# A change to a kernel

A Trainium2 kernel in raw Bass. Each change is traced through the code before it is run; then its result is given, and at the end why.

## The inputs

From the reference program:

~~~python
D_MODEL = 1024
BATCH = 1
SEQ = 256
DEPTH = 2
MIX_WIDTH = D_MODEL // 2
N_BRANCH = 3
A_HEAD_DIM = 64
A_HEADS = MIX_WIDTH // A_HEAD_DIM
A_WIDTH = A_HEADS * A_HEAD_DIM
A_RANK_W = 64
A_RANK_A = 64
A_RANK_G = 128
A_GN_EPS = 64e-5
B_KEY_DIM = 128
B_VAL_DIM = 128
B_HEADS = MIX_WIDTH // B_VAL_DIM
B_WIDTH = B_HEADS * B_VAL_DIM
B_CHUNK = 64
C_HEAD_DIM = 64
C_HEADS = MIX_WIDTH // C_HEAD_DIM
C_KV_HEADS = 2
C_WIDTH = C_HEADS * C_HEAD_DIM
IDX_HEADS = 4
IDX_DIM = C_HEAD_DIM
TOPK_MAX = 256
Q_BLOCK = 128
ROPE_THETA = 10000.0
D_FF = 2816
CONV_WIDTH = 3
NORM_EPS = 1e-6
A_COLS = 3 * A_WIDTH + A_RANK_W + A_RANK_A + A_RANK_G
B_COLS = 4 * B_WIDTH
C_COLS = C_WIDTH + 2 * C_KV_HEADS * C_HEAD_DIM + IDX_HEADS * IDX_DIM + IDX_DIM + IDX_HEADS
GATE_COLS = N_BRANCH * D_MODEL
IN_COLS = A_COLS + B_COLS + C_COLS + GATE_COLS
F32 = jnp.float32
FOX_HEADS = 8
FOX_HEAD_DIM = 64
MLA_HEADS = 8
MLA_Q_RANK = 256
MLA_KV_RANK = 128
MLA_NOPE_DIM = 64
MLA_ROPE_DIM = 32
def setup_inputs(seed=0):
    out = dict(first_inputs(seed))
    for name, value in second_inputs(seed + 1).items():
        if name != "x":
            out[name + "_2"] = value
    return out
def setup_inputs(seed=0):
    import zlib
    import numpy as np
    out = dict(_drawn_inputs(seed))
    spreads = {}
    factors = {'a_gn_g': 3.747,
     'a_gn_b': 3.289,
     'b_gn_g': 3.392,
     'b_gate_2': 2.734,
     'mla_q_norm_2': 4.513}
    for name, (base, spread) in spreads.items():
        noise = np.random.default_rng([zlib.crc32(name.encode()), seed]).standard_normal(out[name].shape)
        drawn = base * np.exp(spread * noise) if base else spread * noise
        out[name] = jnp.asarray(drawn.astype(out[name].dtype))
    for name, factor in factors.items():
        out[name] = (out[name] * factor).astype(out[name].dtype)
    return out
~~~

## The kernel

This version passes the check below. Parts that the changes do not touch are left out, as marked.

~~~python
from contextlib import ExitStack
import numpy as np
import concourse.bass as bass
from concourse import mybir
F32 = mybir.dt.float32
I32 = mybir.dt.int32
ALU = mybir.AluOpType
ACT = mybir.ActivationFunctionType
AX_X = mybir.AxisListType.X
P = 128
T = 256
NBLK = T // P
D = 1024
KT = D // P
DEPTH = 2
D_FF = 2816
MIX = 512
MT_ = MIX // P
HEADS = 8
HD = 64
# ... lines 21 to 24 left out
LEVELS = (1, 2, 4, 8, 16, 32, 64)
# ... lines 26 to 29 left out
GN_EPS = 64e-5
KAPPA = float(np.exp(-0.5))
W_SCALE = 256.0
# ... lines 33 to 35 left out
PART_X = 1.0 / (W_SCALE * X_SCALE)
# ... lines 37 to 49 left out
    at, out = 0, {}
# ... lines 51 to 62 left out
FFN_JOBS = [PAIR] * 22 + [ROWS] * 11
# ... lines 64 to 68 left out
GATES_AT1 = 21
# ... lines 70 to 109 left out
    def __init__(self, nc):
        self.nc, self.by_name, self.stack = nc, {}, ExitStack()
# ... lines 112 to 120 left out
def linker(eng, sig, own):
    count = {}
    def say(ins, name):
        count[name] = count.get(name, 0) + 1
        ins.then_inc(sig(name), 1)
        eng.wait_ge(sig(name), count[name])
    def link(ins):
        say(ins, own)
    def need(name, n=1):
        eng.wait_ge(sig(name), n)
    return link, say, need
class Memory:
    def __init__(self, nc, ctx):
        def sb(name, shape, dt=F32):
            return ctx.enter_context(nc.sbuf_tensor(name, shape, dt))
        self.ring = sb("weight_ring", [P, RING, SLOT])
        self.w_high = sb("weights_high", [P, RING, SLOT], F16)
        self.w_low = sb("weights_low", [P, RING, SLOT], F16)
        self.proj = sb("projected", [P, P_TILES, T])
        self.scratch = sb("scratch", [P, 64 * 256])
        self.h = sb("residual", [P, KT, T])
        self.u_high = sb("normed_high", [P, KT, T], F16)
        self.u_low = sb("normed_low", [P, KT, T], F16)
        self.y = sb("branch_out", [P, 3 * MT_, T])
        self.par = sb("parameters", [P, N_PAR])
        self.small_w = sb("small_weights", [P, 2560])
        self.const = sb("constants", [P, N_CONST])
        self.mla_cos = sb("mla_cos", [P, T])
        self.mla_sin = sb("mla_sin", [P, T])
        self.ps = ctx.enter_context(nc.psum_tensor("banks", [P, 8, 512], F32))
        self.gates = self.scratch[:, 40 * 256:64 * 256].rearrange("p (a t) -> p a t", t=T)
        self.beside_gates = self.scratch[:, 0:40 * 256]
    def c(self, name, width=P):
        return self.const[:, CC[name]:CC[name] + width]
class Cutter:
    def __init__(self, buffer):
        self.buffer, self.at = buffer, 0
# ... lines 158 to 167 left out
class Stream:
    def __init__(self, mem, dram, jobs, full):
        self.mem, self.dram, self.jobs, self.full = mem, dram, jobs, full
# ... lines 171 to 185 left out
    def high(self, act, nc, sig, g, used):
# ... lines 187 to 189 left out
        nc.scalar.activation(self.part(self.mem.w_high, g), self.part(self.mem.ring, g), ACT.Copy,
                             scale=W_SCALE).then_inc(sig("highs"), 1)
# ... lines 192 to 199 left out
        at = slice(k * n + c0, k * n + c0 + m)
# ... lines 201 to 206 left out
def split(nc, act, dve, sig, x, high, low, scale, name, n):
    if act is not None:
        nc.scalar.activation(high, x, ACT.Copy, scale=scale).then_inc(sig(name + "_high"), 1)
# ... lines 210 to 213 left out
def flat(ap):
    return ap.rearrange("p a t -> p (a t)")
class Norm:
    def __init__(self, mem, cut, gain):
        self.mem, self.gain = mem, gain
        self.sq, self.rstd, self.u = cut(KT, T), cut(T), cut(KT, T)
    def squares(self, nc, link, say, need):
        V, h, sq = nc.vector, self.mem.h, self.sq
        link(V.tensor_tensor(sq[:, 0:4, :], h[:, 0:4, :], h[:, 0:4, :], ALU.mult))
        need("upper_squares", 1)
        link(V.tensor_tensor(sq[:, 0:4, :], sq[:, 0:4, :], sq[:, 4:8, :], ALU.add))
        link(V.tensor_tensor(sq[:, 0:2, :], sq[:, 0:2, :], sq[:, 2:4, :], ALU.add))
        say(V.tensor_tensor(sq[:, 0, :], sq[:, 0, :], sq[:, 1, :], ALU.add), "squares")
# ... lines 227 to 229 left out
    def sum(self, pe, sig):
        pe.wait_ge(sig("squares"), 1)
# ... lines 232 to 237 left out
    def root(self, act, nc, sig, say):
        act.wait_ge(sig("mean_square"), 1)
        say(nc.scalar.activation(self.rstd, self.rstd, ACT.Sqrt), "root")
    def scale(self, dve, nc, sig, link, say, out=None):
        dve.wait_ge(sig("root"), 1)
        link(nc.vector.reciprocal(self.rstd, self.rstd))
        dst = self.u if out is None else out
        for k in range(KT):
            gain = self.mem.par[:, self.gain + k:self.gain + k + 1]
            say(nc.vector.scalar_tensor_tensor(out=dst[:, k, :], in0=self.mem.h[:, k, :],
                                               scalar=gain, in1=self.rstd, op0=ALU.mult,
                                               op1=ALU.mult), "normed")
            if out is None and k:
                self.pair(nc, sig, k - 1, dve=dve)
        if out is None:
            self.pair(nc, sig, KT - 1, dve=dve)
    def pair(self, nc, sig, k, act=None, dve=None):
        mem = self.mem
        split(nc, act, dve, sig, self.u[:, k, :], mem.u_high[:, k, :], mem.u_low[:, k, :],
              X_SCALE, "u", k + 1)
    def highs(self, act, nc, sig):
        for k in range(KT):
            act.wait_ge(sig("normed"), k + 1)
            self.pair(nc, sig, k, act=act)
def project_stage(nc, mem, sig, stream, layer, groups, first, gain, loads, beside):
    norm = Norm(mem, Cutter(mem.scratch), gain)
# ... lines 264 to 269 left out
    with nc.Block() as block:
# ... lines 271 to 296 left out
        def _(act):
# ... lines 298 to 306 left out
            for i, grp in enumerate(groups):
# ... lines 308 to 312 left out
                ins.then_inc(sig("bank_free"), 1)
# ... lines 314 to 322 left out
            def need(name, n=1):
                pe.wait_ge(sig(name), n)
# ... lines 325 to 347 left out
class Gates:
    def __init__(self, mem, stream, layer, first, a, b, banks, plan, first_banks=()):
        self.mem, self.stream, self.layer = mem, stream, layer
        self.jobs = list(range(a, b))
        tiles, self.first = 2 * len(self.jobs), first
        self.banks = (first_banks + banks * tiles)[:tiles]
        assert sum(plan) == 2 * len(self.jobs)
        self.slots = [range(sum(plan[:k]), sum(plan[:k + 1])) for k in range(len(plan))]
# ... lines 356 to 359 left out
    def high(self, act, nc, sig, n):
# ... lines 361 to 363 left out
        nc.scalar.activation(raw, raw, ACT.Copy, scale=W_SCALE).then_inc(sig("scaled"), 1)
# ... lines 365 to 375 left out
    def tensor(self, pe, sig, slot):
        mem = self.mem
        for i in self.slots[slot] if slot < len(self.slots) else ():
            n = i // 2
            if i % 2 == 0:
                pe.wait_ge(sig("lows"), n + 1)
            before = [t for t in range(i) if self.banks[t] == self.banks[i]]
            if before:
                pe.wait_ge(sig("gates_out"), before[-1] + 1)
            for k in range(KT):
                mm = product(pe, self.bank(i),
                             self.stream.weight(self.first + self.jobs[n], k, i % 2 * P, P),
                             mem.u_high[:, k, :], mem.u_low[:, k, :], k == 0, k == KT - 1)
            mm.then_inc(sig("gate_done"), 1)
    def out(self, act, nc, sig, i):
        act.wait_ge(sig("gate_done"), i + 1)
        nc.scalar.activation(self.mem.gates[:, 2 * self.jobs[0] + i, :], self.bank(i), ACT.Copy,
                             scale=PART_X).then_inc(sig("gates_out"), 1)
# ... lines 394 to 396 left out
    def scalar(self, act, nc, sig, slot):
        for i in self.slots[slot] if slot < len(self.slots) else ():
            if i:
                self.out(act, nc, sig, i - 1)
            if i % 2 == 0 and i // 2 + 2 < len(self.jobs):
                self.high(act, nc, sig, i // 2 + 2)
    def end(self, act, nc, sig):
        self.out(act, nc, sig, 2 * len(self.jobs) - 1)
def merge_stage(nc, mem, sig, stream, layer, first, bias):
    y_pair = mem.proj[:, 0:3 * MT_, :].bitcast(F16)
    m_pair = mem.proj[:, 3 * MT_:3 * MT_ + KT, :].bitcast(F16)
    cut = Cutter(mem.beside_gates)
# ... lines 409 to 414 left out
    def open_gates(act, br):
        gates = mem.gates[:, KT * br:KT * (br + 1), :]
# ... lines 417 to 423 left out
        ins.then_inc(sig("gates_open"), 1)
# ... lines 425 to 514 left out
def ffn_stage(nc, mem, sig, stream, layer, first, gain, conv, factor, loads=()):
    cut = Cutter(mem.scratch)
    norm = Norm(mem, cut, gain)
    RB = 3
# ... lines 519 to 529 left out
    with nc.Block() as block:
# ... lines 531 to 539 left out
        def _(act):
# ... lines 541 to 547 left out
            for j in range(PAIRS):
# ... lines 549 to 551 left out
                if conv:
# ... lines 553 to 558 left out
                    ins.then_inc(sig("tap_now"), 1)
# ... lines 560 to 563 left out
                else:
                    say(nc.scalar.activation(sg[:, j % RB, :], half(j, 0), ACT.Sigmoid,
                                             scale=PART_X), "gate_sigmoid")
# ... lines 567 to 573 left out
        def _(dve):
# ... lines 575 to 586 left out
            for j in range(PAIRS):
                if conv:
                    need("tap_now", j + 1)
                    for lag in (1, 2):
                        for n in range(2):
                            col = (2 - lag) * 44 + j + 22 * n
                            ins = nc.vector.scalar_tensor_tensor(
# ... lines 594 to 602 left out
                    s, gate, val = sg[:, j % RB, :], c[:, j % RB, 0, :], c[:, j % RB, 1, :]
# ... lines 604 to 651 left out
def final_norm_stage(nc, mem, sig, gain, store=None):
    norm = Norm(mem, Cutter(mem.scratch), gain)
    with nc.Block() as block:
# ... lines 655 to 668 left out
        if store is not None:
            @block.sync
            def _(sp):
                sp.wait_ge(sig("normed"), KT)
# ... lines 673 to 675 left out
class Solver:
    def __init__(self, mem, mt, t, tt, x, c):
        self.mem, self.mt, self.t, self.tt, self.x, self.c = mem, mt, t, tt, x, c
    def pool(self, pool, nc, sig, n):
        mem, LV = self.mem, len(LEVELS)
        pool.wait_ge(sig("mt_ready"), n + 1)
        for lv in range(LV):
            c = self.x if lv == 0 else self.c
            if lv > 1:
                pool.wait_ge(sig("c_used"), n * LV + lv)
            mask = mem.c("levels", LV * P)[:, lv * P:(lv + 1) * P]
            for g in range(2):
                hs = slice(4 * g, 4 * g + 4)
# ... lines 689 to 695 stand in the diff
            mm = pe.transpose(mem.ps[:, h // 4, (h % 4) * P:(h % 4 + 1) * P], self.x[:, h, :],
                              mem.c("ident"))
        mm.then_inc(sig("c_used"), 1)
        pe.wait_ge(sig("masked"), n + 1)
        for lv in range(1, LV):
            pe.wait_ge(sig("c_ready"), 2 * (n * LV + lv + 1))
            for g in range(2):
                pe.wait_ge(sig("t_ready"), 2 * (n * (LV) + lv - 1) + g + 1)
# ... lines 704 to 707 left out
            for g in range(2):
                pe.wait_ge(sig("x_ready"), 2 * (n * (LV - 1) + lv - 1) + g + 1)
                for h in range(4 * g, 4 * g + 4):
                    at = slice((h % 4) * P, (h % 4 + 1) * P)
                    mm = pe.matmul(mem.ps[:, 2 + g, at], self.x[:, h, :], self.tt[:, h, :],
                                   start=True, stop=True)
                    if lv < LV - 1:
# ... lines 715 to 721 stand in the diff
                if g == 0:
                    act.wait_ge(sig("x_summed"), n * (LV - 1) + lv)
                else:
# ... lines 725 to 731 stand in the diff
            return buffer[:, 4 * g:4 * g + 4, :]
        def bank(b):
            return mem.ps[:, b, :].rearrange("p (h t) -> p h t", h=4)
        dve.wait_ge(sig("c_used"), n * LV + 1)
        for g in range(2):
            link(nc.vector.tensor_tensor(four(self.t, g), bank(g), eye, ALU.add))
            say(nc.vector.tensor_tensor(four(self.tt, g), four(self.x, g), eye, ALU.add), "t_ready")
        for lv in range(1, LV):
            for g in range(2):
                dve.wait_ge(sig("growth_summed"), 2 * (n * (LV - 1) + lv - 1) + g + 1)
                if lv < LV - 1:
                    link(nc.vector.tensor_tensor(four(self.t, g), four(self.t, g), bank(4 + g),
# ... lines 744 to 749 stand in the diff
        cut = Cutter(mem.scratch)
        self.z = z = [cut(MT_, T) for _ in range(8)]
        self.ar = cut(MT_, 4, 2, HD)
# ... lines 753 to 758 stand in the diff
        self.mixed = cut.buffer[:, 0:14 * T].rearrange("p (a t) -> p a t", a=14)
        self.vector = {9: [self.shift_low_rank], 10: [self.shift], 11: [self.keys_squared],
                       13: [self.decays_summed], 14: [self.decays_centred],
                       15: [self.keys_guarded, self.keys_mixed], 16: [self.bonus_products],
                       17: [self.keys_unit], 18: [self.bonus_values, self.operands_near],
                       19: [self.operands_far], 20: [self.operands_state], "end": []}
        self.scalar = {8: [self.low_rank_in], 10: [self.gates_of_a], 13: [self.exps],
                       14: [self.keys_root], "end": []}
        self.tensor = {9: [self.low_rank_up], 11: [self.keys_sum], 15: [self.bonus_sum], "end": []}
    def two(self, b):
        return self.mem.ps[:, b:b + 2, :].rearrange("p a (b t) -> p (a b) t", t=T)
    def col(self, name, i):
        return self.mem.par[:, C1[name] + i:C1[name] + i + 1]
# ... lines 772 to 775 left out
        V, mixed, a_all = self.nc.vector, self.mixed, self.mem.proj[:, 0:14, :]
# ... lines 777 to 780 left out
    def shift(self, link, say, need, tiles=tuple(range(12))):
# ... lines 782 to 787 left out
        V, z = self.nc.vector, self.z
# ... lines 789 to 795 left out
        V, z = self.nc.vector, self.z
# ... lines 797 to 801 left out
        V, z = self.nc.vector, self.z
# ... lines 803 to 806 left out
    def decays_centred(self, link, say, need):
        V, z, mids, b1 = self.nc.vector, self.z, self.mids, slice(P, T)
# ... lines 809 to 818 left out
        V, z, one_ka = self.nc.vector, self.z, self.one_ka
# ... lines 820 to 827 left out
        V = self.nc.vector
# ... lines 829 to 834 left out
        say(self.nc.vector.tensor_tensor(self.bonus, self.two(4), self.p_v, ALU.mult), "bonus")
    def operands_near(self, link, say, need):
        V, z, ar, q64 = self.nc.vector, self.z, self.ar, self.q64
        need("exps", 7)
        link(V.scalar_tensor_tensor(out=ar.rearrange("p a q r t -> p (a q) r t")[:, :, 0, :],
                                    in0=q64(z[2]), scalar=-1.0, in1=q64(z[6]),
                                    op0=ALU.mult, op1=ALU.mult))
# ... lines 842 to 846 left out
        V = self.nc.vector
# ... lines 848 to 852 left out
    def operands_state(self, link, say, need):
        V, z, p_r, p_k = self.nc.vector, self.z, self.p_r, self.p_k
        b0, b1 = slice(0, P), slice(P, T)
# ... lines 856 to 858 left out
        link(V.scalar_tensor_tensor(out=p_k[:, :, b1], in0=z[2][:, :, b1], scalar=-1.0,
                                    in1=z[4][:, :, b1], op0=ALU.mult, op1=ALU.mult))
    def low_rank_in(self, link, say, need):
        need("shifted", 2)
        A, wa, gd = self.nc.scalar.activation, self.wa, self.gd
        link(A(wa[0:HD, :], wa[0:HD, :], ACT.Tanh))
        say(A(gd, gd, ACT.Sigmoid), "low_rank_ready")
    def gates_of_a(self, link, say, need):
        need("shifted", 14)
        need("up_summed", 3)
        A = self.nc.scalar.activation
# ... lines 870 to 879 left out
    def exps(self, link, say, need):
        A, z, b0, b1 = self.nc.scalar.activation, self.z, slice(0, P), slice(P, T)
        need("sums_centred", 1)
        say(A(flat(z[6]), flat(z[6]), ACT.Exp, scale=-KAPPA), "exps")
        say(A(flat(z[7]), flat(z[5]), ACT.Exp, scale=-KAPPA), "exps")
        say(A(flat(z[5]), flat(z[5]), ACT.Exp, scale=KAPPA), "exps")
# ... lines 886 to 902 left out
    def head_sums(self, pe, b, src, name):
        for i in range(2):
            mm = pe.matmul(self.mem.ps[:, b + i, :], self.mem.c("bones"),
                           flat(src[:, 2 * i:2 * i + 2, :]), start=True, stop=True)
        mm.then_inc(self.sig(name), 1)
    def keys_sum(self, pe, need):
        need("decay_sigmoid", 4)
        need("kk_squares", 1)
        self.head_sums(pe, 2, self.bt, "kk_sum")
    def bonus_sum(self, pe, need):
        need("a_sigmoid", 4)
        need("rk", 4)
        self.head_sums(pe, 4, self.kt, "bonus_sum")
def rwkv_stage(nc, mem, sig, rwkv, gates):
    z, ar, bt, kt, btp, ktp = rwkv.z, rwkv.ar, rwkv.bt, rwkv.kt, rwkv.btp, rwkv.ktp
# ... lines 918 to 929 stand in the diff
        @block.sync
        def _(sp):
            gates.sync(sp, sig)
        @block.vector
# ... lines 934 to 939 stand in the diff
            say(V.tensor_copy(kh_t, ps[:, 7, :]), "by_token")
            for n in range(NBLK):
                for kind, (seen_a, seen_r) in enumerate(((mt, qb), (ak, qk))):
                    for i, j in enumerate(BANK_ORDER):
                        need("pairs_summed", n * 8 + kind * 4 + i + 1)
                        src = ps[:, 4 * kind + j, :].rearrange("p (h q r t) -> p h q r t", h=2, q=2, r=2)
                        for r, (dst, mask) in enumerate(((seen_a, "strict"), (seen_r, "incl"))):
                            m = mem.c(mask).rearrange("p (q t) -> p q t", q=2).unsqueeze(1)
                            ins = V.tensor_tensor(
                                dst[:, 2 * j:2 * j + 2, :].rearrange("p h (q t) -> p h q t", q=2),
                                src[:, :, :, r, :], m.to_broadcast([P, 2, 2, HD]), ALU.mult)
                            if (kind, j, r) == (1, 3, 1):
                                say(ins, "masked")
                            elif (kind, j, r) == (0, 3, 0):
# ... lines 954 to 996 stand in the diff
            for n in range(NBLK):
                solver.pool(pool, nc, sig, n)
            gates.lows(pool, nc, sig)
        @block.tensor
        def _(pe):
            def need(name, n=1):
                pe.wait_ge(sig(name), n)
            for i in range(MT_):
                for n in range(NBLK):
                    pe.transpose(ps[:, 4 + n, i * P:(i + 1) * P], p_v[:, i, n * P:(n + 1) * P],
                                 mem.c("ident"))
# ... lines 1008 to 1011 left out
            def of_head(by_token, s, n=0):
                at = n * MIX + (2 * (s % 4) + s // 4) * HD
                return by_token[:, at:at + HD]
            def v_t(n, s):
                return of_head(flat(p_v), s, n)
            for n in range(NBLK):
                if n:
                    need("state", 1)
                for kind, (near, far) in enumerate(((bt, btp), (kt, ktp))):
                    for h in HEAD_ORDER:
                        o = ps[:, 4 * kind + h // 2, (h % 2) * T:(h % 2 + 1) * T]
                        for q, left in enumerate((near, far)):
                            mm = pe.matmul(o[:, q * P:(q + 1) * P],
                                           left[hp(h), h % 4, n * P:(n + 1) * P],
                                           ar[hp(h), h % 4, 2 * n + q, :, :].rearrange("p r t -> p (r t)"),
# ... lines 1027 to 1033 stand in the diff
                    if n:
                        mm = pe.matmul(o, p_k[hp(h), h % 4, b1], state[hp(h), h % 4, :],
                                       start=False, stop=True)
                mm.then_inc(sig("rhs_summed"), 1)
                need("rhs", n + 1)
                need("t_ready", 2 * len(LEVELS) * (n + 1))
                for h in range(HEADS):
                    mm = pe.matmul(ps[:, 4, h * HD:(h + 1) * HD], tt[:, h, :],
                                   rhs[:, h * HD:(h + 1) * HD], start=True, stop=True)
# ... lines 1043 to 1053 stand in the diff
                    for h in range(HEADS):
                        o = ps[hp(h), 1, (h % 4) * HD:(h % 4 + 1) * HD]
                        pe.matmul(o, of_head(bh_t, h), sa[:, h * HD:(h + 1) * HD],
                                  start=True, stop=False)
                        mm = pe.matmul(o, of_head(kh_t, h), v_t(n, h),
# ... lines 1059 to 1070 stand in the diff
    cut = Cutter(mem.beside_gates)
    key, cs, acc, vt = (cut(NH, T) for _ in range(4))
    diff = [cut(NH, T) for _ in range(2)]
    fac = [cut(NH, T) for _ in range(2)]
# ... lines 1075 to 1077 left out
    ps, par = mem.ps, mem.par
# ... lines 1079 to 1082 left out
    def flat(ap):
        return ap.rearrange("p a t -> p (a t)")
# ... lines 1085 to 1088 left out
    def two(b):
        return ps[:, b:b + 2, :].rearrange("p a (b t) -> p (a b) t", t=T)
    with nc.Block() as block:
        @block.vector
        def _(dve):
# ... lines 1094 to 1116 left out
            for h in range(NH):
                ins = V.tensor_scalar(key[:, h, :], key[:, h, :], lb_inv[:, h:h + 1], None, ALU.mult)
# ... lines 1119 to 1128 left out
            def gather(n):
# ... lines 1130 to 1132 left out
                else:
                    src = ps[:, 4 + 2 * (n % 2):6 + 2 * (n % 2), :].rearrange("p a (b t) -> p (a b) t", t=P)
                    if n <= len(LEVELS):
                        lv = len(LEVELS) - n
# ... lines 1137 to 1177 left out
        def _(act):
            link, say, need = linker(act, sig, "act_ops")
            A = nc.scalar.activation
# ... lines 1181 to 1207 left out
            def need(name, n=1):
                pe.wait_ge(sig(name), n)
# ... lines 1210 to 1252 left out
class Attention:
    def __init__(self, mem, cut, q, k, v, scale, bias, gates, first_slot=0):
        self.gates, self.first_slot = gates, first_slot
        self.mem, self.q, self.k, self.v, self.scale, self.bias = mem, q, k, v, scale, bias
        self.prob = [cut(T) for _ in range(3)]
        self.turned = [cut(T) for _ in range(3)]
        self.low, self.sums = cut(16), cut(16)
        self.units = [(h, n) for n in range(NBLK) for h in range(HEADS)]
    def vector(self, dve, nc, sig, link, say):
        V = nc.vector
        for i in range(len(self.units) + 1):
            if i < len(self.units):
                w = P * (self.units[i][1] + 1)
                dve.wait_ge(sig("scores"), i + 1)
                link(V.tensor_reduce(self.low[:, i:i + 1], self.mem.ps[:, i % 2, 0:w], AX_X, ALU.max))
                say(V.tensor_scalar(self.low[:, i:i + 1], self.low[:, i:i + 1], -self.scale, None,
                                    ALU.mult), "row_max")
            if i:
                j = i - 1
                w = P * (self.units[j][1] + 1)
                dve.wait_ge(sig("prob"), j + 1)
                link(V.reciprocal(self.sums[:, j:j + 1], self.sums[:, j:j + 1]))
                say(V.tensor_scalar(self.prob[j % 3][:, 0:w], self.prob[j % 3][:, 0:w],
                                    self.sums[:, j:j + 1], None, ALU.mult), "prob_scaled")
    def scalar(self, act, nc, sig, say):
        for i in range(len(self.units) + 2):
            if i < len(self.units):
                w = P * (self.units[i][1] + 1)
                act.wait_ge(sig("row_max"), i + 1)
                if i >= 3:
                    act.wait_ge(sig("prob_turned"), i - 2)
                say(nc.scalar.activation(self.prob[i % 3][:, 0:w], self.mem.ps[:, i % 2, 0:w], ACT.Exp,
                                         bias=self.low[:, i:i + 1], scale=self.scale,
                                         accum_out=self.sums[:, i:i + 1]), "prob")
            if i >= 2:
                j = i - 2
                w = P * (self.units[j][1] + 1)
                act.wait_ge(sig("prob_turned"), j + 1)
                if j >= 3:
                    act.wait_ge(sig("attended"), j - 2)
                say(nc.scalar.copy(self.turned[j % 3][:, 0:w], self.mem.ps[:, 3 + j % 2, 0:w]),
                    "turned_out")
            self.gates.scalar(act, nc, sig, self.first_slot + i)
        self.gates.end(act, nc, sig)
    def tensor(self, pe, sig):
        mem, n_units = self.mem, len(self.units)
        for i in range(n_units + 4):
            if i < n_units:
# ... lines 1301 to 1306 left out
                self.bias(pe, mem.ps[:, i % 2, :], h, n).then_inc(sig("scores"), 1)
# ... lines 1308 to 1343 left out
    cut = Cutter(mem.beside_gates)
    score = [cut(T) for _ in range(NBLK)]
    bias = [cut(T) for _ in range(NBLK)]
    part, wi, top, vt = cut(T), cut(NBLK, 4), cut(8), cut(NBLK, P)
    ps = mem.ps
# ... lines 1349 to 1371 left out
            say(V.tensor_copy(vt, ps[:, 5, 0:T].rearrange("p (n d) -> p n d", n=NBLK)), "values")
# ... lines 1373 to 1408 left out
            def need(name, n=1):
                pe.wait_ge(sig(name), n)
# ... lines 1411 to 1433 left out
def mla_angles_stage(nc, mem, sig, pos):
    cut = Cutter(mem.scratch)
# ... lines 1436 to 1441 left out
    with nc.Block() as block:
        @block.sync
        def _(sp):
            sp.dma_start(where.bitcast(I32), pos.to_broadcast([P, T])).then_inc(sig("positions"), 16)
# ... lines 1446 to 1474 left out
    at = len(FFN_JOBS)
# ... lines 1476 to 1482 left out
def fox_stage(nc, mem, sig, gates):
    cut = Cutter(mem.beside_gates)
    vt, logf, size, c8 = cut(NBLK, MIX), cut(T), cut(T), cut(T)
    ps, par = mem.ps, mem.par
    f = mem.proj[0:HEADS, X_F, :]
    logf, size, c8 = (b[0:HEADS, :] for b in (logf, size, c8))
    bias = par[0:HEADS, C2["fox_b"]:C2["fox_b"] + 1]
# ... lines 1490 to 1501 left out
    with nc.Block() as block:
# ... lines 1503 to 1510 left out
            say(V.tensor_copy(vt, ps[:, 0:2, :]), "values")
# ... lines 1512 to 1534 left out
        def _(pe):
# ... lines 1536 to 1540 left out
            pe.wait_ge(sig("values"), 1)
# ... lines 1542 to 1546 left out
    cut = Cutter(mem.beside_gates)
    qf, kf, vt = cut(HEADS, T), cut(HEADS, T), cut(NBLK, MIX)
    sq, rstd = cut(3, T), cut(2, T)
    ps, par = mem.ps, mem.par
# ... lines 1551 to 1567 left out
            say(V.tensor_tensor(sq, c_all, c_all, ALU.mult), "squares")
# ... lines 1569 to 1590 left out
            say(V.tensor_copy(vt, ps[:, 1:3, :]), "values")
# ... lines 1592 to 1613 left out
            def need(name, n=1):
                pe.wait_ge(sig(name), n)
# ... lines 1616 to 1651 left out
        self.nc, self.mem, self.sig = nc, mem, sig
        cut = Cutter(mem.scratch)
# ... lines 1654 to 1656 left out
        self.vnew, self.rhs, self.state = cut(MIX), cut(MIX), cut(MT_, HD)
# ... lines 1658 to 1661 left out
        self.squares = self.z[3:5]
# ... lines 1663 to 1682 left out
    def two(self, b):
        return self.mem.ps[:, b:b + 2, :].rearrange("p a (b t) -> p (a b) t", t=T)
# ... lines 1685 to 1687 left out
        V, decay = self.nc.vector, self.decay
        need("bank_free", 2)
        link(V.tensor_scalar(decay, decay, self.par8("dt_bias"), None, ALU.add))
        say(V.scalar_tensor_tensor(out=self.size, in0=decay, scalar=-1.0, in1=decay,
                                   op0=ALU.mult, op1=ALU.max), "a_size")
    def gate_sums(self, link, say, need):
        V, size = self.nc.vector, self.size
        need("log_term", 1)
        link(V.scalar_tensor_tensor(out=size, in0=self.decay, scalar=0.0, in1=size, op0=ALU.max,
                                    op1=ALU.add))
# ... lines 1698 to 1703 left out
        V, x, conv, par = self.nc.vector, self.x, self.conv, self.mem.par
# ... lines 1705 to 1740 left out
        V = self.nc.vector
        link(V.reciprocal(flat(root), flat(root)))
        say(V.scalar_tensor_tensor(out=flat(x), in0=flat(x), scalar=factor, in1=flat(root),
                                   op0=ALU.mult, op1=ALU.mult), "unit")
    def columns(self, link, say, need):
        V, cols = self.nc.vector, self.cols
# ... lines 1747 to 1751 left out
        V, kq, b1 = self.nc.vector, self.kq, slice(P, T)
        need("beta_spread", 1)
        kq5 = kq.rearrange("p a n w t -> p (a n) w t")
        say(V.scalar_tensor_tensor(out=kq5[:, :, 0, :],
                                   in0=flat(self.k).rearrange("p (a t) -> p a t", t=P), scalar=-1.0,
                                   in1=self.mem.ps[:, 6:8, :].rearrange("p a (b t) -> p (a b) t", t=P),
                                   op0=ALU.mult, op1=ALU.mult), "beta_keys")
        link(V.tensor_copy(kq5[:, :, 1, :], flat(self.q).rearrange("p (a t) -> p a t", t=P)))
        spread = self.mem.ps[:, 2, :].rearrange("p (a t) -> p a t", a=MT_)
# ... lines 1761 to 1763 left out
        V = self.nc.vector
# ... lines 1765 to 1772 left out
        A, size = self.nc.scalar.activation, self.size
        need("a_size", 1)
        link(A(self.ea, self.par8("a_log"), ACT.Exp))
        link(A(size, size, ACT.Exp, scale=-1.0))
        say(A(size, size, ACT.Ln, bias=1.0), "log_term")
# ... lines 1778 to 1793 left out
    def head_sums(self, pe, b, src, name):
        for i in range(2):
            mm = pe.matmul(self.mem.ps[:, b + i, :], self.mem.c("bones"),
                           flat(src[:, 2 * i:2 * i + 2, :]), start=True, stop=True)
        mm.then_inc(self.sig(name), 1)
# ... lines 1799 to 1812 left out
        ps, mem = self.mem.ps, self.mem
# ... lines 1814 to 1840 left out
def delta_stage(nc, mem, sig, delta, gates):
    z, kq, vt, kt, qh, kh = delta.z, delta.kq, delta.vt, delta.kt, delta.qh, delta.kh
    vnew, rhs, state, cols, gsum = delta.vnew, delta.rhs, delta.state, delta.cols, delta.gsum
    k, dz, two, ps, par = delta.k, delta.dz, delta.two, mem.ps, mem.par
# ... lines 1845 to 1848 left out
    def hp(s):
        return slice(HD * (s // 4), HD * (s // 4) + HD)
    def head(s):
        return 2 * (s % 4) + s // 4
    with nc.Block() as block:
# ... lines 1854 to 1857 left out
        def _(dve):
            link, say, need = linker(dve, sig, "dve_ops")
            V = nc.vector
            for n in range(NBLK):
# ... lines 1862 to 1872 left out
                if n == 0:
                    kt4 = kt.rearrange("p (a b d) -> p b a d", a=4, b=2)
                    for b in range(2):
                        ins = V.tensor_tensor(kt4[:, b, :, :], kt4[:, b, :, :],
# ... lines 1877 to 1909 left out
        def _(act):
            link, say, need = linker(act, sig, "act_ops")
            A = nc.scalar.activation
            for n in range(NBLK):
# ... lines 1914 to 1916 left out
                for s in range(HEADS):
                    need("rows_spread", n * 2 + s // 4 + 1)
                    say(A(dec[:, s, :], ps[:, 2 + s // 4, (s % 4) * P:(s % 4 + 1) * P], ACT.Exp,
                          bias=cols[:, 0, n, head(s):head(s) + 1]), "decay")
# ... lines 1921 to 1935 left out
        def _(pe):
            def need(name, n=1):
                pe.wait_ge(sig(name), n)
            for n in range(NBLK):
# ... lines 1940 to 1978 left out
                if n == 0:
                    need("keys_to_end", 2)
                    for s in range(HEADS):
                        h = head(s)
                        mm = pe.matmul(ps[hp(s), 1, (s % 4) * HD:(s % 4 + 1) * HD],
# ... lines 1984 to 1988 left out
            delta.head_sums(pe, 2, z[0], "out_square_sums")
            gates.tensor(pe, sig, 1)
    sig.end()
# ... lines 1992 to 1998 stand in the diff
FOX_SLOTS = (1, 1, 0) * 4
MLA_SLOTS = (1, 1) + (1, 0) * 8
def hybrid_blocks(nc, w1, w2, par1, par2, small1, small2, xt, const, pos, out):
    with ExitStack() as ctx:
        mem = Memory(nc, ctx)
        full = [ctx.enter_context(nc.semaphore("slot_full_%d" % i)) for i in range(RING)]
# ... lines 2005 to 2007 left out
        def row(ap, layer):
            return ap[bass.ds(layer, 1)].rearrange("a p n -> (a p) n")
# ... lines 2010 to 2016 left out
        with nc.Fori(0, DEPTH) as layer:
            stream = Stream(mem, w1, JOBS1, full)
            loads = [lambda sp: sp.dma_start(mem.par[:, 0:N_PAR1], row(par1, layer)),
                     lambda sp: sp.dma_start(mem.small_w[:, 0:2 * MIX], row(small1, layer))]
            rwkv = Rwkv(nc, mem, sig)
# ... lines 2022 to 2028 stand in the diff
                      Gates(mem, stream, layer, GATES_AT1, 8, GATE_JOBS, (2, 7), DSA_SLOTS))
            merge_stage(nc, mem, sig, stream, layer, GATES_AT1 + GATE_JOBS, None)
            ffn_stage(nc, mem, sig, stream, layer, FFN_AT1, C1["ffn_g"],
# ... lines 2032 to 2035 left out
        with nc.Fori(0, DEPTH) as layer:
            stream = Stream(mem, w2, JOBS2, full)
            loads = [lambda sp: sp.dma_start(mem.par[:, 0:N_PAR2], row(par2, layer)),
                     lambda sp: sp.dma_start(mem.small_w[:], row(small2, layer))]
# ... lines 2040 to 2070 left out
def pack_block1(i):
    w1 = np.zeros((DEPTH, len(JOBS1), P, SLOT), np.float32)
    par = np.zeros((DEPTH, P, N_PAR1), np.float32)
    small = np.zeros((DEPTH, P, 2 * MIX), np.float32)
# ... lines 2075 to 2102 left out
def pack_block2(i):
    w2 = np.zeros((DEPTH, len(JOBS2), P, SLOT), np.float32)
    par = np.zeros((DEPTH, P, N_PAR2), np.float32)
    small = np.zeros((DEPTH, P, 2560), np.float32)
# ... lines 2107 to 2152 left out
~~~

## The check

Each version is built for the chip and then run in the instruction-level simulator with its race detector on. The run must end, and the outputs must be finite and agree with the reference within bounds. A version can fail by a data race, a semaphore race, a deadlock, NaN or inf, wrong values, a read of memory that it has not written, or a refusal by the build. The simulator fills memory that was never written with NaN and refuses most reads of bytes that still belong to an earlier tile.

## Change 1, to the kernel above

~~~diff
--- before.py
+++ after.py
@@ -689,7 +689,7 @@
                 ins = nc.gpsimd.tensor_tensor(c[:, hs, :], self.mt[:, hs, :],
                                               mask.unsqueeze(1).to_broadcast([P, 4, P]), ALU.mult)
                 ins.then_inc(sig("c_ready"), 1)
-    def tensor(self, pe, sig, n):
+    def tensor(self, pe, sig, n, beside={}):
         mem, LV = self.mem, len(LEVELS)
         pe.wait_ge(sig("c_ready"), 2 * (n * LV + 1))
         for h in range(HEADS):
@@ -715,7 +715,9 @@
                         mm = pe.matmul(mem.ps[:, 4 + g, at], self.tt[:, h, :], self.x[:, h, :],
                                        start=True, stop=True)
                 mm.then_inc(sig("growth_summed"), 1)
-    def scalar(self, act, nc, sig, n):
+            for step in beside.get(lv, ()):
+                step(pe)
+    def scalar(self, act, nc, sig, n, beside={}):
         mem, LV = self.mem, len(LEVELS)
         for lv in range(1, LV):
             for g in range(2):
@@ -725,7 +727,9 @@
                     act.wait_ge(sig("c_used"), n * LV + lv + 1)
                 nc.scalar.copy(self.x[:, 4 * g:4 * g + 4, :].rearrange("p h t -> p (h t)"),
                                mem.ps[:, g, :]).then_inc(sig("x_ready"), 1)
-    def vector(self, dve, nc, sig, n, link, say):
+            for step in beside.get(lv, ()):
+                step()
+    def vector(self, dve, nc, sig, n, link, say, beside={}):
         mem, LV = self.mem, len(LEVELS)
         eye = mem.c("ident").unsqueeze(1).to_broadcast([P, 4, P])
         def four(buffer, g):
@@ -744,6 +748,42 @@
                                                  ALU.add))
                 say(nc.vector.tensor_tensor(four(self.tt, g), four(self.tt, g), bank(2 + g),
                                             ALU.add), "t_ready")
+            for step in beside.get(lv, ()):
+                step()
+class TokenNorm:
+    def __init__(self, mem, sig, wide, square, stat, heads, width, eps):
+        self.mem, self.sig, self.wide, self.square = mem, sig, wide, square
+        self.heads, self.width, self.eps = heads, width, eps
+        self.total, self.spread = stat[:, 0:heads], stat[:, heads:2 * heads]
+    def by_head(self, ap):
+        return ap.rearrange("p (h d) -> p h d", d=self.width)
+    def all_of_head(self, small):
+        return small.unsqueeze(2).to_broadcast([P, self.heads, self.width])
+    def centre(self, nc, link):
+        V, x = nc.vector, self.by_head(self.wide)
+        link(V.tensor_reduce(self.total, x, AX_X, ALU.add))
+        link(V.tensor_scalar(self.total, self.total, -1.0 / self.width, None, ALU.mult))
+        link(V.tensor_tensor(x, x, self.all_of_head(self.total), ALU.add))
+    def squares(self, nc, link, say):
+        V = nc.vector
+        link(V.tensor_tensor(self.square, self.wide, self.wide, ALU.mult))
+        link(V.tensor_reduce(self.spread, self.by_head(self.square), AX_X, ALU.add))
+        say(V.tensor_scalar(self.spread, self.spread, 1.0 / self.width, self.eps, ALU.mult, ALU.add),
+            "variance")
+    def root(self, act, nc, say, n):
+        act.wait_ge(self.sig("variance"), n)
+        say(nc.scalar.activation(self.spread, self.spread, ACT.Sqrt), "std")
+    def scale(self, nc, link, say, need, n):
+        V, x = nc.vector, self.by_head(self.wide)
+        need("std", n)
+        link(V.reciprocal(self.spread, self.spread))
+        say(V.tensor_tensor(x, x, self.all_of_head(self.spread), ALU.mult), "normed")
+    def turn(self, pe, n, bank):
+        pe.wait_ge(self.sig("normed"), n)
+        for i in range(MT_):
+            mm = pe.transpose(self.mem.ps[:, bank, i * P:(i + 1) * P],
+                              self.wide[:, i * P:(i + 1) * P], self.mem.c("ident"))
+        mm.then_inc(self.sig("normed_turned"), 1)
 class Rwkv:
     def __init__(self, nc, mem, sig):
         self.nc, self.mem, self.sig = nc, mem, sig
@@ -753,6 +793,7 @@
         self.bt, self.kt, self.btp, self.ktp = (cut(MT_, T) for _ in range(4))
         self.rhs, self.sa, self.state, self.kh_t = cut(MIX), cut(MIX), cut(MT_, HD), cut(MIX)
         self.jump, self.one_ka, self.mids = cut(MT_, 2), cut(MT_), cut(MT_, 4)
+        self.stat = cut(2 * HEADS)
         self.p_r, self.p_k, self.p_v = (mem.proj[:, i:i + 4, :] for i in (A_R, A_K, A_V))
         self.wa, self.gd = mem.proj[:, A_WA, :], mem.proj[:, A_G, :]
         self.bonus, self.gate, self.out = mem.y[:, 4:8, :], mem.y[:, 8:12, :], mem.y[:, 0:4, :]
@@ -918,12 +959,14 @@
     rhs, sa, state, kh_t = rwkv.rhs, rwkv.sa, rwkv.state, rwkv.kh_t
     p_r, p_k, p_v = rwkv.p_r, rwkv.p_k, rwkv.p_v
     bonus, gate, out = rwkv.bonus, rwkv.gate, rwkv.out
-    ps, two, col, head_sums = mem.ps, rwkv.two, rwkv.col, rwkv.head_sums
+    ps, two, col = mem.ps, rwkv.two, rwkv.col
     b0, b1 = slice(0, P), slice(P, T)
     bh_t = mem.proj[:, A_WA:A_WA + 2, :].rearrange("p a t -> p (a t)")
     mt, t_, tt, x, c, qb, ak, qk = (
         zi.rearrange("p a t -> p (a t)").rearrange("p (h t) -> p h t", h=HEADS) for zi in z)
     solver = Solver(mem, mt, t_, tt, x, c)
+    norm = TokenNorm(mem, sig, rhs, kh_t, rwkv.stat, HEADS, HD, GN_EPS)
+    TURN_BANK = (7, 6)
     def hp(s):
         return slice(HD * (s // 4), HD * (s // 4) + HD)
     with nc.Block() as block:
@@ -934,6 +977,25 @@
         def _(dve):
             link, say, need = linker(dve, sig, "dve_ops")
             V = nc.vector
+            def leave(n):
+                need("normed_turned", n + 1)
+                need("bonus_shifted", MT_)
+                for i in range(MT_):
+                    at = slice(n * P, (n + 1) * P)
+                    ins = V.scalar_tensor_tensor(out=out[:, i, at],
+                                                 in0=ps[:, TURN_BANK[n], i * P:(i + 1) * P],
+                                                 scalar=col("gn_g", i), in1=bonus[:, i, at],
+                                                 op0=ALU.mult, op1=ALU.add)
+                    if i == MT_ - 1:
+                        say(ins, "turned_read")
+                    else:
+                        link(ins)
+                link(V.tensor_tensor(out[:, :, at], out[:, :, at], gate[:, :, at], ALU.mult))
+            def tail(n):
+                return {1: [lambda: norm.centre(nc, link)],
+                        2: [lambda: norm.squares(nc, link, say)],
+                        4: [lambda: norm.scale(nc, link, say, need, n + 1)],
+                        5: [lambda: leave(n)]}
             need("turned", 1)
             say(V.tensor_copy(p_v, two(4)), "by_token")
             say(V.tensor_copy(bh_t, ps[:, 6, :]), "by_token")
@@ -954,43 +1016,32 @@
                                 say(ins, "mt_ready")
                             else:
                                 link(ins)
-                solver.vector(dve, nc, sig, n, link, say)
+                solver.vector(dve, nc, sig, n, link, say, tail(0) if n else {})
                 need("rhs_summed", n + 1)
                 say(V.tensor_copy(rhs.rearrange("p (b a) -> p b a", b=2), ps[:, 6:8, 0:T]), "rhs")
                 need("sa_summed", n + 1)
                 say(V.tensor_copy(sa, ps[:, 4, :]), "sa")
                 need("y_summed", n + 1)
-                say(V.tensor_copy(out[:, :, n * P:n * P + P],
-                                  ps[:, 0, :].rearrange("p (a t) -> p a t", a=MT_)), "y_out")
+                say(V.tensor_copy(rhs, ps[:, 0, :]), "y_out")
                 if n == 0:
                     need("state_summed", 1)
                     say(V.tensor_copy(flat(state), ps[:, 1, 0:MT_ * HD]), "state")
-            need("mean_sum", 1)
-            link(V.scalar_tensor_tensor(out=z[0], in0=two(2), scalar=-1.0 / HD, in1=out,
-                                        op0=ALU.mult, op1=ALU.add))
-            say(V.tensor_tensor(flat(z[1]), flat(z[0]), flat(z[0]), ALU.mult), "deviations")
-            need("var_sum", 1)
-            say(V.tensor_scalar(z[1], two(4), 1.0 / HD, GN_EPS, ALU.mult, ALU.add), "variance")
-            need("std", 1)
-            link(V.reciprocal(flat(z[1]), flat(z[1])))
-            link(V.tensor_tensor(flat(z[0]), flat(z[0]), flat(z[1]), ALU.mult))
-            for i in range(MT_):
-                link(V.tensor_scalar(z[0][:, i, :], z[0][:, i, :], col("gn_g", i), col("gn_b", i),
-                                     ALU.mult, ALU.add))
-            link(V.tensor_tensor(z[0], z[0], bonus, ALU.add))
-            link(V.tensor_tensor(out, z[0], gate, ALU.mult))
+            for steps in tail(1).values():
+                for step in steps:
+                    step()
         @block.scalar
         def _(act):
             link, say, need = linker(act, sig, "act_ops")
             A = nc.scalar.activation
             gates.begin(act, nc, sig)
-            for n in range(NBLK):
-                solver.scalar(act, nc, sig, n)
+            for i in range(MT_):
+                say(A(bonus[:, i, :], bonus[:, i, :], ACT.Identity, bias=col("gn_b", i)),
+                    "bonus_shifted")
+            solver.scalar(act, nc, sig, 0)
+            solver.scalar(act, nc, sig, 1, {2: [lambda: norm.root(act, nc, say, 1)]})
+            norm.root(act, nc, say, 2)
             gates.scalar(act, nc, sig, 0)
             gates.scalar(act, nc, sig, 1)
-            need("variance", 1)
-            say(A(flat(z[1]), flat(z[1]), ACT.Sqrt), "std")
-            gates.scalar(act, nc, sig, 2)
             gates.end(act, nc, sig)
         @block.gpsimd
         def _(pool):
@@ -1027,7 +1078,10 @@
                                            start=True, stop=True)
                         if h % 2:
                             mm.then_inc(sig("pairs_summed"), 1)
-                solver.tensor(pe, sig, n)
+                solver.tensor(pe, sig, n, {5: [lambda pe: norm.turn(pe, 1, TURN_BANK[0])]} if n
+                              else {})
+                if n:
+                    need("turned_read", 1)
                 for h in range(HEADS):
                     o = ps[:, 6 + h // 4, (h % 4) * HD:(h % 4 + 1) * HD]
                     mm = pe.matmul(o, ak[:, h, :], v_t(n, h), start=True, stop=(n == 0))
@@ -1043,11 +1097,11 @@
                 mm.then_inc(sig("sa_summed"), 1)
                 need("sa", n + 1)
                 for h in range(HEADS):
-                    o = ps[hp(h), 0, (h % 4) * P:(h % 4 + 1) * P]
-                    pe.matmul(o, sa[:, h * HD:(h + 1) * HD], qb[:, h, :], start=True, stop=False)
-                    mm = pe.matmul(o, v_t(n, h), qk[:, h, :], start=False, stop=(n == 0))
+                    o = of_head(ps[:, 0, :], h)
+                    pe.matmul(o, qb[:, h, :], sa[:, h * HD:(h + 1) * HD], start=True, stop=False)
+                    mm = pe.matmul(o, qk[:, h, :], v_t(n, h), start=False, stop=(n == 0))
                     if n:
-                        mm = pe.matmul(o, state[hp(h), h % 4, :], p_r[hp(h), h % 4, b1],
+                        mm = pe.matmul(o, p_r[hp(h), h % 4, b1], state[hp(h), h % 4, :],
                                        start=False, stop=True)
                 mm.then_inc(sig("y_summed"), 1)
                 if n == 0:
@@ -1059,12 +1113,8 @@
                                        start=False, stop=True)
                     mm.then_inc(sig("state_summed"), 1)
             gates.tensor(pe, sig, 0)
-            need("y_out", 2)
-            head_sums(pe, 2, out, "mean_sum")
+            norm.turn(pe, 2, TURN_BANK[1])
             gates.tensor(pe, sig, 1)
-            need("deviations", 1)
-            head_sums(pe, 4, z[1], "var_sum")
-            gates.tensor(pe, sig, 2)
     sig.end()
 def hgrn_stage(nc, mem, sig, gates):
     NH = MIX // P
@@ -1992,7 +2042,7 @@
 def in_groups():
     groups = tile_groups([(i // 2, (i % 2) * P, P, 0, i) for i in range(C_WI)])
     return groups + [[(C_WI // 2, 0, 4, 0, C_WI)]]
-RWKV_SLOTS = (1, 1, 4)
+RWKV_SLOTS = (4, 2)
 HGRN_SLOTS = (2,) + (1, 1, 0) * 2 + (1, 0, 0, 2, 1)
 DSA_SLOTS = (4,) + (1, 0, 0) * 4
 DELTA_SLOTS = (1, 5)
@@ -2022,7 +2072,7 @@
             project_stage(nc, mem, sig, stream, layer, in_groups(), 0, C1["mix_g"], loads,
                           rwkv)
             rwkv_stage(nc, mem, sig, rwkv,
-                       Gates(mem, stream, layer, GATES_AT1, 0, 3, (1, 6, 7), RWKV_SLOTS))
+                       Gates(mem, stream, layer, GATES_AT1, 0, 3, (2, 3, 5), RWKV_SLOTS))
             hgrn_stage(nc, mem, sig,
                        Gates(mem, stream, layer, GATES_AT1, 3, 8, (2, 3), HGRN_SLOTS))
             dsa_stage(nc, mem, sig,
~~~

### Trace

1. The diff, in order.
- Solver.tensor, scalar and vector gain `beside={}`, which runs steps after level `lv`.
- New class TokenNorm: buffers wide, square and stat; semaphores variance, std, normed, normed_turned.
- Rwkv gains `self.stat = cut(2 * HEADS)`.
- rwkv_stage: `head_sums` leaves the unpack; `norm` uses rhs and kh_t; `TURN_BANK = (7, 6)`.
- DVE: `leave` and `tail` added. Output y goes to rhs instead of `out`; the old z[0]/z[1] tail is removed, with waits mean_sum and var_sum, and std moves.
- ACT: four in-place bonus adds (bonus_shifted), root at level 2 of n=1, root 2 afterwards; the third gate slot is dropped.
- PE: turn 1 at level 5, `need("turned_read", 1)`, y operands swapped, turn 2; waits y_out 2 and deviations 1 removed.
- Slots (1,1,4) become (4,2); gate banks (1,6,7) become (2,3,5).

2. Space. scratch holds 64*256 = 16384 floats. z takes 8*1024 = 8192, ar 2048 (10240), four operands 4096 (14336), rhs 512, sa 512, state 256, kh_t 512 (16128), jump 8, one_ka 4, mids 16 (16156). stat ends at 16172, so 212 floats (848 bytes) remain. Gate outputs 0..5 land at 10240 to 11776, which is bt and part of kt. rhs at 14336, kh_t and stat lie clear. bt and kt are last read by PE in the n=1 pairs, long before any gate_done.

3. Is the transposed y right? Old: `o[d,t]` = sum of sa[j,d] qb[j,t]. New: qb as lhsT, sa as rhs gives [t,d]. qk with v_t and p_r with state swap the same way. The destination is `of_head(ps[:, 0, :], h)`, columns (2*(s%4)+s//4)*64. For s=0: 0. s=5: (2+1)*64 = 192. s=7: 448. Transposing columns 128i..128i+127 gives tile s%4, partitions 64*(s//4) up: s=5 lands at tile 1, partitions 64 to 127, which is the old `ps[hp(h), 0, ...]` place. The layouts agree.

4. Accumulation in bank 0. Each head opens with start=True, clearing the bank's written bits on all quadrants, as the Trainium skill's PSUM page states. The heads run one after another, and each head's two or three matmuls finish before the next start, so no open group loses its bits. The K=64 product comes once per head, between K=128 products that use every row group; matmuls start and complete in program order.

5. Does y overwrite live rhs? `say(V.tensor_copy(rhs, ps[:, 0, :]), "y_out")` follows `need("sa_summed", n + 1)`, whose matmuls are the readers of rhs. At n=1 rhs is rewritten by the "rhs" copy after solver.vector, whose level 5 ran leave(0), which waited for normed_turned 1. PE's transposes of rhs are therefore complete.

6. Does the square overwrite live kh_t? PE reads it in the n=0 state matmuls. DVE waits `need("state_summed", 1)` before entering n=1, and squares(0) comes at level 2 of n=1. Closed.

7. Deadlock in n=1. DVE finishes level 1 and centres. Level 2: ACT issues both x copies before root waits variance 1. Those copies release PE's growth 2, DVE finishes level 2 and posts variance 1. ACT posts std 1 and proceeds to level 3. DVE at the end of level 4 waits std 1 and posts normed 1. PE posts both level-5 growths before turn waits normed 1; DVE level 5 then waits normed_turned 1. Level 6 follows on all three. `range(1, LV)` is 1..6, so keys 1, 2, 4 and 5 all run. No cycle.

8. Bank 7 in n=1. Pairs kind 1 fill banks 4 to 7, and DVE reads them before masked. Solver products use banks 0 to 5. Turn 1 waits normed 1, which DVE posts after those mask reads, each followed by its own wait. Next writer: rhs products into banks 6 and 7. Could they meet leave(0)'s reads? `need("turned_read", 1)` stands before them; the fourth read carries that increment and the first three were linked. Closed.

9. Removed `need("y_out", 2)` on PE. It guarded head_sums reading `out`; the new reader of y is turn 2, behind normed 2, which follows the y_out copy on DVE. Bank 0 reuse in n=1 is behind `need("state", 1)`, posted after y_out 1 on DVE.

10. Gates. Tiles 0..5 take banks 2,3,5,2,3,5; the plan sums to 6 = 2*3. Banks 2 and 3 were last read by DVE before t_ready 28, on which PE waited. Bank 5's last DVE read, at level 5, precedes that too. Tile 3 waits gates_out 1, tile 4 waits 2, tile 5 waits 3. ACT reaches out(0) after root(2), which needs variance 2 and hence y_summed 2; PE has already issued that, so PE waiting in slot 0 blocks nobody. ACT outs: 0,1,2 in slot 0, 3,4 in slot 1, 5 in end. high(2) is still issued at i=0. Lines inside `high` are left out, but its place before the first out is unchanged.

11. Turn 2 writes bank 6, whose last readers are the second rhs copy; PE waited "rhs" 2. Gate tiles 4 and 5 use banks 3 and 5 while DVE reads bank 6. Different banks.

12. Legality and arithmetic. `leave` has in0 in PSUM and in1 in SBUF, so one PSUM tensor; ACT and DVE touch no foreign bank. Reduce of [P,8,64] gives [P,8]. Mean scale is -1/64, variance 1/64 plus GN_EPS, then root and reciprocal, as before. Old result: (x*g + b + bonus)*gate. New: x*g + (bonus + b), times gate. `bonus` comes from project_stage, and ACT adds `gn_b` once per tile; DVE waits bonus_shifted 4. Both halves of `out` are written, at = 0:128 and 128:256.

13. Semaphores. variance, std and normed each reach 2. Their second increments depend on y_summed 2, after every wait for 1. turned_read 2 needs normed_turned 2, after PE's wait for 1. Whether lines 1008 to 1011 use the dropped `head_sums` is not visible; PE's printed uses of it are gone.

14. Weighing. No fault found. The riskiest access is turn 1 into bank 7 with the rhs products behind it; `need("turned_read", 1)` closes it. The reuse of rhs is closed by normed_turned 1 before the second "rhs" copy. The forecast is a pass.

Verdict before the run: it passes the check (chance of passing: 90 in 100).

### Result

The version failed with a data race.

~~~text
PsumBankConflict: PSUM bank conflict (core 0): PE WRITE(banks) and the earlier PE WRITE(banks) both use PSUM bank 0, partitions 0-31, and nothing orders them: the earlier instruction is PE instruction #1457 and engine PE is only synchronized with PE instructions through #1445. PSUM collision: two Tensor Engine matmuls from different row tiles (stationary operands at SBUF partitions 0 and 64, tiling mode 64x128) write the same PSUM bank quadrant (partitions 0-127 and 0-127) without ordering. The PE array runs different row tiles of one tiling mode concurrently; on trn2 this is NRT error 1004 (PSUM_COLLISION) at 4 or more fp32 columns per matmul and silently wrong sums at 1-2 columns.
Prior Instruction I-2728 :  PE Matmult out=[dt.float32@banks_set+384:[[4096, 128], [1, 64]]] in=[dt.float32@scratch_set+15552:[[16384, 64], [1, 64]], dt.float32@projected_set+896:[[10496, 64], [1, 128]]] start_tensor_calc=False stop_tensor_calc=True tile_size=(64, 128) tile_position=(0, 0) 
Current Instruction I-2731 :  PE Matmult out=[dt.float32@banks_set+64:[[4096, 128], [1, 64]]] in=[dt.float32@scratch_set+1063936:[[16384, 64], [1, 64]], dt.float32@projected_set+671872:[[10496, 64], [1, 128]]] start_tensor_calc=False stop_tensor_calc=True tile_size=(64, 128) tile_position=(64, 0) 
~~~

## Trying a fix

Both instructions are the added-state y product at n=1. The prior writes column 384, s=3, with state and `p_r` at partition 0; the current writes column 64, s=4, with both at 64. Since `hp(h)` switches at s=4, the stationary row tiles differ, yet `o = of_head(ps[:, 0, :], h)` puts both over all 128 partitions of bank 0. The K=128 products between them carry no wait. The old `ps[hp(h), 0, ...]` gave the halves different quadrants; step 4 rested on program order, which is not enough across row tiles. The repair must give each half its own bank, as the rhs products do with `6 + h // 4`. Banks 6 and 7 are adjacent and already released by "rhs"; the y_out copy must then restore head order. No other printed product mixes row tiles this way.

~~~diff
--- before.py
+++ after.py
@@ -1023,5 +1023,6 @@
                 say(V.tensor_copy(sa, ps[:, 4, :]), "sa")
                 need("y_summed", n + 1)
-                say(V.tensor_copy(rhs, ps[:, 0, :]), "y_out")
+                say(V.tensor_copy(rhs.rearrange("p (a b d) -> p b a d", a=4, b=2),
+                                  ps[:, 6:8, 0:T].rearrange("p b (a d) -> p b a d", a=4)), "y_out")
                 if n == 0:
                     need("state_summed", 1)
@@ -1098,5 +1099,5 @@
                 need("sa", n + 1)
                 for h in range(HEADS):
-                    o = of_head(ps[:, 0, :], h)
+                    o = ps[:, 6 + h // 4, (h % 4) * HD:(h % 4 + 1) * HD]
                     pe.matmul(o, qb[:, h, :], sa[:, h * HD:(h + 1) * HD], start=True, stop=False)
                     mm = pe.matmul(o, qk[:, h, :], v_t(n, h), start=False, stop=(n == 0))
~~~

Row tile 0 now writes bank 6 and row tile 64 bank 7. PE has waited for "rhs" before reusing them. At n=0 the next pairs wait for "state", after y_out; at n=1 turn 2 waits for normed 2, also after it. Slot s returns to column (2*(s%4)+s//4)*64. No space or count changes. The four-dimensional copy and a hidden fault in the new tail are the remaining risks, both small. Chance of passing: 88 in 100.

The patched version passed the check.

The run confirms that separate banks for the two row tiles close the reported conflict, and that the rearranged copy gives outputs within bounds; the patched version was not run on a chip. It cures the fault without a new wait: `need("rhs", n + 1)` and `need("sa", n + 1)` already stood before these products. It gives up no part of the change. Separate banks were not the only possible repair, as the try's "must" has it: a wait between the writes of the two row tiles would also have met the rule.

## Why change 1 failed

The deciding rule, in the message and the Trainium skill's PSUM page, is that two row tiles must not write one bank and quadrant at once, and that software must keep them apart. Before the change, `hp(h)` in the destination did so by quadrant. The page reports error 1004 or wrong sums for overlapping row tiles of one mode; the run does not show whether the two 128-row products between would keep this pair apart on a chip.

The trace in hindsight. Step 4 went wrong in what it drew from this sentence: "The K=64 product comes once per head, between K=128 products that use every row group; matmuls start and complete in program order." It took issue and completion order, and the full-height products between, as ordering PSUM writes of two row tiles.

Step 3 compared `ps[hp(h), 0, ...]` with the new destination by final layout only. It missed that each head's write grew from 64 partitions to 128.

The rhs products showed the safe form: `o = ps[:, 6 + h // 4, ...]` keeps heads 0 to 3 and heads 4 to 7 in different banks although their state products use the same `hp(h)`. Setting that line beside `of_head(ps[:, 0, :], h)` would have exposed the fault. The "No fault found" of step 14 was therefore wrong, and the step ranked the wrong access as riskiest. The scratch total of 16172 floats in step 2 and the wait order around bank 7 in step 8 hold on the printed lines.

To carry over. When a change swaps matmul operands or moves the output, list for each product with K below 128 its stationary start partition beside its output bank and quadrants. Two row tiles of one tiling mode that write the same bank quadrant need a wait or an explicit drain between them, or separate banks or quadrants; PE program order does not count.
